# A change to a kernel

A Trainium2 kernel in raw Bass. Each change is traced through the code before it is run; then its result is given, and at the end why.

## The inputs

From the reference program:

~~~python
D_MODEL = 2048
BATCH = 1
SEQ = 512
DEPTH = 1
EPS = 1e-6
MLA_HEADS = 16
MLA_Q_RANK = 512
MLA_KV_RANK = 512
MLA_NOPE = 128
MLA_ROPE = 64
MLA_V = D_MODEL // MLA_HEADS
ROPE_THETA = 10000.0
Q_BLOCK = 128
GLA_HEADS = 4
GLA_DK = D_MODEL // 2 // GLA_HEADS
GLA_DV = D_MODEL // GLA_HEADS
GLA_GATE_RANK = 16
GLA_TAU = 16.0
GLA_CHUNK = 64
PEER_HEADS = 8
PEER_NKEYS = 128
PEER_N = PEER_NKEYS * PEER_NKEYS
PEER_DQ = 256
PEER_HALF = PEER_DQ // 2
PEER_TOPK = 16
PEER_TOKEN_BLOCK = 128
IN_SPLITS = (MLA_Q_RANK, MLA_KV_RANK, MLA_ROPE,
             GLA_HEADS * GLA_DK, GLA_HEADS * GLA_DK, GLA_HEADS * GLA_DV,
             GLA_GATE_RANK, GLA_HEADS * GLA_DV, D_MODEL, D_MODEL)
D_IN = 11344
kernel_name = 'hybrid_mla_gla_peer_block'
_drawn_inputs = setup_inputs
def setup_inputs(seed: int = 0) -> dict:
    key = jax.random.key(seed)
    ks = jax.random.split(key, 24)
    f32 = jnp.float32
    L, D = DEPTH, D_MODEL
    def nrm(k, shape, scale):
        return jax.random.normal(k, shape, f32) * scale
    def gain(k, shape):
        return 1.0 + 0.01 * jax.random.normal(k, shape, f32)
    x = jax.random.normal(ks[0], (BATCH, SEQ, D), f32)
    offset = jax.random.randint(ks[1], (BATCH, 1), 0, 4096, dtype=jnp.int32)
    positions = offset + jnp.arange(SEQ, dtype=jnp.int32)[None, :]
    return {
        'x': x,
        'positions': positions,
        'g_norm_mix': gain(ks[2], (L, D)),
        'w_in': nrm(ks[3], (L, D, D_IN), D ** -0.5),
        'b_gate': nrm(ks[4], (L, 2, D), 0.1),
        'g_cq': gain(ks[5], (L, MLA_Q_RANK)),
        'w_uq': nrm(ks[6], (L, MLA_Q_RANK, MLA_HEADS * (MLA_NOPE + MLA_ROPE)), MLA_Q_RANK ** -0.5),
        'g_ckv': gain(ks[7], (L, MLA_KV_RANK)),
        'w_ukv': nrm(ks[8], (L, MLA_KV_RANK, MLA_HEADS * (MLA_NOPE + MLA_V)), MLA_KV_RANK ** -0.5),
        'g_qn': gain(ks[9], (L, MLA_NOPE)),
        'g_qr': gain(ks[10], (L, MLA_ROPE)),
        'g_kn': gain(ks[11], (L, MLA_NOPE)),
        'g_kr': gain(ks[12], (L, MLA_ROPE)),
        'w_a2': nrm(ks[13], (L, GLA_GATE_RANK, GLA_HEADS * GLA_DK), GLA_GATE_RANK ** -0.5),
        'b_a': nrm(ks[14], (L, GLA_HEADS * GLA_DK), 0.1),
        'g_gla_out': gain(ks[15], (L, GLA_DV)),
        'w_out': nrm(ks[16], (L, D, D), D ** -0.5),
        'g_norm_ffn': gain(ks[17], (L, D)),
        'w_pq': nrm(ks[18], (L, D, PEER_HEADS * PEER_DQ), D ** -0.5),
        'sub_keys': nrm(ks[19], (L, PEER_HEADS, 2, PEER_NKEYS, PEER_HALF), PEER_HALF ** -0.5),
        'u_emb': nrm(ks[20], (L, PEER_N, D), D ** -0.5),
        'v_emb': nrm(ks[21], (L, PEER_N, D), 0.5),
    }
def setup_inputs(seed=0):
    import zlib
    import numpy as np
    out = dict(_drawn_inputs(seed))
    spreads = {}
    factors = {'g_norm_mix': 2.677,
     'g_cq': 36.245,
     'g_ckv': 39.652,
     'g_qn': 40.5,
     'g_qr': 57.795,
     'g_kn': 43.317,
     'g_kr': 64.0,
     'g_gla_out': 122.108,
     'g_norm_ffn': 62.22}
    for name, (base, spread) in spreads.items():
        noise = np.random.default_rng([zlib.crc32(name.encode()), seed]).standard_normal(out[name].shape)
        drawn = base * np.exp(spread * noise) if base else spread * noise
        out[name] = __import__('jax').numpy.asarray(drawn.astype(out[name].dtype))
    for name, factor in factors.items():
        out[name] = (out[name] * factor).astype(out[name].dtype)
    return out
~~~

## The kernel

This version passes the check below. Parts that the changes do not touch are left out, as marked.

~~~python
from contextlib import ExitStack
import numpy as np
import concourse.bass as bass
from concourse import mybir
F32 = mybir.dt.float32
F32R = mybir.dt.float32r
I32 = mybir.dt.int32
U32 = mybir.dt.uint32
U8 = mybir.dt.uint8
ALU = mybir.AluOpType
ACT = mybir.ActivationFunctionType
AX_X = mybir.AxisListType.X
P = 128
D = 2048
S = 512
KC = D // P
TB = S // P
EPS = 1e-6
NOPE, ROPE = 128, 64
HEADS, GROUPS = 16, 4
HG = HEADS // GROUPS
LATENT = 512
LC = LATENT // P
DK, DV = 256, 512
DKC, DVC = DK // P, DV // P
# ... lines 26 to 31 stand in the diff
PRE_TILES = 2 * LC + 1
GROUP_TILES = 24
OUT_TILES = KC
ROUTE_TILES = KC
TILES = PRE_TILES + GROUPS * GROUP_TILES + OUT_TILES + ROUTE_TILES
PROJ_USES = ["q0", "q1", "nq0", "q2", "nq1", "q3", "nq2", "qpe0", "nq3", "qpe1", "nqpe0",
# ... lines 38 to 40 left out
WIDE_USES = ([f"v{i}" for i in range(4)] + [f"s{i}" for i in range(16)]
             + [f"gv{i}" for i in range(4)] + [f"go{i}" for i in range(4)])
SIDE_USES = ([f"pt{i}" for i in range(16)] + [f"kt{i}" for i in range(3)]
             + ["lvd"] + [f"lv{i}" for i in range(7)]
             + [f"st{b}{c}" for b in range(3) for c in range(2)] + ["no"])
PRE_USES = (["ssx"] + [f"c{i}" for i in range(4)] + ["ncq"] + [f"c{i}" for i in range(4, 8)]
            + ["nckv", "kpe", "nk", "kd", "kr"])
NORM_ORDER = ["q0", "q1", "q2", "q3", "qpe0", "qpe1", "k0", "k1", "k2", "k3"]
COLS = {}
def _columns():
# ... lines 51 to 57 stand in the diff
NCOLS = _columns()
class Ring:
    def __init__(self, banks, full, free):
        self.banks, self.full, self.free = banks, full, free
    def pos(self, n, it=0, per=0):
        r = len(self.banks)
        assert per % r == 0
        return n % r, n // r + it * (per // r)
class Chain:
    def __init__(self, eng, sem):
        self.eng, self.sem, self.base, self.k = eng, sem, 0, 0
# ... lines 69 to 75 left out
    def leave(self, count):
        assert self.k == self.saved[1], f"chain of {self.k} steps"
        self.base, self.k = self.saved[0] + count * self.saved[1], 0
def build(nc, a):
    ctx = ExitStack()
    with ctx:
        def sem(name):
            return ctx.enter_context(nc.semaphore(name))
        base = 16512
        KB = 1024
        def at(name, shape, off, dt=F32):
            return nc.alloc_sbuf_tensor_at(name, shape, dt, offset=base + off)
        W0 = 0
        H0 = 48 * KB
        C0 = H0 + 64 * KB
# ... lines 91 to 93 left out
        G0 = A0 + 2 * KB
        X0 = G0 + 8 * KB
# ... lines 96 to 111 left out
        ident = at("ident", [P, P], E0)
# ... lines 113 to 135 left out
        turn = at("turn", [P, S], C0 + 4 * KB)
        red = at("red", [P, 2, S], C0 + 6 * KB)
        lv_wide = at("lv_wide", [P, 8, P], C0 + 12 * KB)
        qT = at("qT", [P, HG, S], X0)
        kT = at("kT", [P, HG, S], X0 + 8 * KB)
        qpe = at("qpe", [P, 2, S], X0 + 16 * KB)
        v_tok = at("v_tok", [P, TB, HG * P], X0 + 20 * KB)
        n_r = at("n_r", [P, 2, S], X0 + 28 * KB)
        n_t = at("n_t", [P, S], X0 + 32 * KB)
        n_sq = at("n_sq", [P, 2, S], X0 + 34 * KB)
        probs = at("probs", [P, 3, S], X0 + 28 * KB)
        probsT = at("probsT", [P, 2, S], X0 + 34 * KB)
        gq = at("gq", [P, DKC, S], X0)
        zb = at("zb", [P, DKC, S], X0 + 4 * KB)
        sq4 = at("sq4", [P, 4, S], X0)
        gk = at("gk", [P, DKC, S], X0 + 8 * KB)
        state = at("state", [P, DKC, DV], X0 + 8 * KB)
        gv = at("gv", [P, TB, DV], X0 + 12 * KB)
        kf = at("kf", [P, DKC, S], X0 + 20 * KB)
        ef = at("ef", [P, DKC, S], X0 + 24 * KB)
        goT = at("goT", [P, DVC, S], X0 + 20 * KB)
        qf = at("qf", [P, DKC, S], X0 + 28 * KB)
        sig = at("sig", [P, 2, S], X0 + 32 * KB)
        ktok = at("ktok", [P, 3, DK], X0 + 36 * KB)
        m_raw = at("m_raw", [P, KC, S], X0)
        x2T = at("x2T", [P, KC, S], X0)
        b_r = at("b_r", [P, S], X0 + 32 * KB)
# ... lines 163 to 169 stand in the diff
        cand = at("cand", [P, TB, TOPK, TOPK], M0)
        hot = at("hot", [P, TB, TOPK, TOPK], M0)
        gates = at("gates", [P, TB * PH * TOPK], M0 + 4 * KB)
        top_s = at("top_s", [P, 2, TB, TOPK], M0 + 6 * KB)
        top_i = at("top_i", [P, 2, TB, TOPK], M0 + 6 * KB + 512, U32)
# ... lines 175 to 179 left out
        ids = at("ids", [P, TB * PH * TOPK + TOPK], A0 - 64, I32)
        u_buf = [at(f"u_buf{i}", [P, D], W0 + 8 * KB * i) for i in range(4)]
        v_buf = [at(f"v_buf{i}", [P, D], W0 + 8 * KB * (4 + i)) for i in range(4)]
        h2_cur = at("h2_cur", [P, D], W0 + 64 * KB)
        x2_cur = at("x2_cur", [P, KC, P], W0 + 72 * KB)
        y_out = at("y_out", [P, D], W0 + 80 * KB)
# ... lines 186 to 191 stand in the diff
        bank = [ctx.enter_context(nc.psum_tensor(f"bank{i}", [P, 512], F32)) for i in range(8)]
        full = [sem(f"bank{i}_full") for i in range(8)]
        free = [sem(f"bank{i}_free") for i in range(8)]
        proj = Ring(bank[0:2], full[0:2], free[0:2])
        wide = Ring(bank[2:6], full[2:6], free[2:6])
        side = Ring(bank[6:8], full[6:8], free[6:8])
        PB, WB, SB = len(PRE_USES), 0, 0
        NP, NW, NS = len(PROJ_USES), len(WIDE_USES), len(SIDE_USES)
        PX, SX = PB + GROUPS * NP, GROUPS * NS
        def P_(name, g):
            return proj.pos(PB + PROJ_USES.index(name), g, NP)
        def W_(name, g):
            return wide.pos(WIDE_USES.index(name), g, NW)
# ... lines 205 to 208 left out
        def opened(eng, ring, pos):
            eng.wait_ge(ring.free[pos[0]], pos[1] + 1)
            return ring.banks[pos[0]]
        def filled(eng, ring, pos):
            eng.wait_ge(ring.full[pos[0]], pos[1] + 1)
            return ring.banks[pos[0]]
        def fill(ins, ring, pos):
            ins.then_inc(ring.full[pos[0]], 1)
        def release(ins, ring, pos):
            ins.then_inc(ring.free[pos[0]], 1)
        def evacuated(eng, ring, pos):
            eng.wait_ge(ring.free[pos[0]], pos[1] + 2)
        const_in = sem("const_in")
        x_loaded = [sem(f"x_loaded{i}") for i in range(4)]
        pool_stop = sem("pool_stop")
# ... lines 224 to 271 left out
        scores_used = sem("scores_used")
# ... lines 273 to 275 left out
        ids_ready = sem("ids_ready")
        idu_ready = sem("idu_ready")
        idv_ready = sem("idv_ready")
        u_in = [sem(f"u_in{i}") for i in range(4)]
        v_in = [sem(f"v_in{i}") for i in range(4)]
        dot_done = sem("dot_done")
        gelu_done = sem("gelu_done")
        wts_ready = sem("wts_ready")
        diag_ready = sem("diag_ready")
        row_added = sem("row_added")
        x2_cut = sem("x2_cut")
        acc_full = sem("acc_full")
        q_exp = sem("q_exp")
# ... lines 289 to 294 stand in the diff
        def col(name, i=0, rows=P, start=0):
            c = COLS[name][0] + i
            return cols[start:start + rows, c:c + 1]
        block = ctx.enter_context(nc.Block())
        @block.sync
        def _(sp):
            sp.dma_start(cols[:, 0:NCOLS], a["cols"]).then_inc(const_in, 16)
            sp.dma_start(ones[:, :], a["ones"]).then_inc(const_in, 16)
            for c in range(4):
                sp.dma_start(x_in[:, 4 * c:4 * c + 4, :], a["xT"][:, 4 * c:4 * c + 4, :]).then_inc(x_loaded[c], 16)
            sp.dma_start(pos_i[:, :], a["positions"].broadcast_to([P, S])).then_inc(const_in, 16)
            for t, name in ((ident, "ident"), (causal, "causal"), (pair_ones, "pair_ones"), (rot, "rot"),
                            (dup, "dup"), (rot_dup, "rot_dup"), (lv_wide, "lv_mask"), (iota, "iota")):
                flat = t[:, :] if len(t.shape) == 2 else t[:, :, :]
                sp.dma_start(flat, a[name]).then_inc(const_in, 16)
            for t in range(2):
                sp.dma_start(w_raw[t][:, :], a["w_tiles"][t]).then_inc(w_loaded[t], 16)
            with sp.Fori(1, TILES // 2) as j:
                for t in range(2):
                    sp.wait_ge(w_split, 2 * j + t - 1)
                    src = a["w_tiles"][bass.ds(2 * j + t, 1), :, :].rearrange("a p n -> (a p) n")
# ... lines 316 to 321 stand in the diff
            times_one = ones[:, :].unsqueeze(1).broadcast_to([P, D // P, P])
            def split(t, buf, loads, first=False):
                pool.wait_ge(w_loaded[buf], loads)
                if not first:
                    pool.wait_ge(w_begun, t)
                    apart(pool, pool_stop)
# ... lines 328 to 334 left out
            with pool.Fori(1, TILES // 2) as j:
# ... lines 336 to 338 left out
            def gather(table, buf, which, r, s, landed, used, credit):
                pool.wait_ge(used, s * TOPK + r + credit - 3)
                apart(pool, pool_stop)
                pool.indirect_dma_start(buf[r % 4][:, :], None, table,
                                        bass.IndirectOffsetOnAxis(which[:, r:r + 1], 0)).then_inc(landed[r % 4], 16)
            filled(pool, side, side.pos(SX + KC + ROUTE_TILES - 1))
            pool.wait_ge(idu_ready, 1)
            for r in range(TOPK):
                gather(a["u_emb"], u_buf, id_u[:, 0, :], r, 0, u_in, dot_done, DOT_CREDIT)
            def both(s, par):
                pool.wait_ge(idu_ready, s + 1)
                pool.wait_ge(idv_ready, s)
                for r in range(TOPK):
# ... lines 352 to 364 stand in the diff
                pe.sem_inc(free[i], 1)
            mm = nc.tensor.matmul
            def three(out, lhs, rhs, first, last, begins=False):
                ins = mm(out, lhs[0], rhs[0], start=first, stop=False)
                if begins:
                    ins.then_inc(w_begun, 1)
                mm(out, lhs[0], rhs[1], start=False, stop=False)
                return mm(out, lhs[1], rhs[0], start=False, stop=last)
# ... lines 373 to 384 left out
            for k in range(KC):
                pe.wait_ge(x_squared, k + 1)
                last = mm(ps[:, :], ones[:, :], x_sq[:, k, :], start=k == 0, stop=k == KC - 1)
# ... lines 388 to 409 left out
            with pe.Fori(0, GROUPS) as g:
# ... lines 411 to 564 left out
                for b in range(TB):
# ... lines 566 to 577 left out
                    if b < 3:
                        evacuated(pe, side, S_(f"kt{b}", g))
                        for c in range(DKC):
                            ps = opened(pe, side, S_(f"st{b}{c}", g))
                            fill(mm(ps[:, :], ktok[:, b, c * P:(c + 1) * P], gv[:, b, :], start=True, stop=True),
# ... lines 583 to 586 left out
                for e in range(DVC):
                    last = mm(ps[:, :], ones[:, :], sq4[:, e, :], start=e == 0, stop=e == DVC - 1)
# ... lines 589 to 593 left out
            T3 = PRE_TILES + GROUPS * GROUP_TILES
            pe.wait_ge(m_lo, 1)
            with pe.Fori(0, OUT_TILES // 2) as j:
# ... lines 597 to 599 left out
            pe.wait_ge(x2_squared, OUT_TILES)
            ps = opened(pe, proj, pos)
            for k in range(KC):
                last = mm(ps[:, :], ones[:, :], x2_sq[:, k, :], start=k == 0, stop=k == KC - 1)
            fill(last, proj, pos)
            for k in range(KC):
# ... lines 606 to 612 stand in the diff
            pe.wait_ge(h2_lo, KC)
            pe.wait_ge(keys_in, 16)
            with pe.Fori(0, PH) as j:
                for i in range(2):
                    pos = proj.pos(P4 + i, j, 2)
                    project(proj, pos, T4 + 2 * j + i, (T4 + i) % 2)
                    evacuated(pe, proj, pos)
                    sp_ = side.pos(S4 + i, j, 2)
                    ps = opened(pe, side, sp_)
                    pe.wait_ge(keys_in, 16)
                    for b in range(TB):
                        last = mm(ps[:, b * KEYS:(b + 1) * KEYS], q_pq[:, b * P:(b + 1) * P],
                                  keysT[:, bass.ds(2 * j + i, 1), :].rearrange("p a n -> p (a n)"), start=True, stop=True)
                    fill(last, side, sp_)
# ... lines 627 to 652 stand in the diff
            A = nc.scalar.activation
            def rsqrt(out, ps, n):
                link(A(out, ps, ACT.Ln, scale=1.0 / n, bias=EPS))
                return A(out, out, ACT.Exp, scale=-0.5)
            for k in range(KC):
# ... lines 658 to 664 left out
            rsqrt(pr[:, :], ps[:, :], D).then_inc(rs_ready, 1)
            for k in range(KC):
                act.wait_ge(h_ready, k + 1)
                A(h_hi[:, k, :], x_in[:, k, :], ACT.Copy).then_inc(hi_ready, 1)
            act.wait_ge(lo_ready, KC)
            def latent_out(j):
                ps = filled(act, proj, R_(f"c{j}"))
                A(c_sq[:, j, :], ps[:, :], ACT.Square).then_inc(latent_squared, 1)
                release(A(c_raw[:, j, :], ps[:, :], ACT.Copy), proj, R_(f"c{j}"))
# ... lines 674 to 678 left out
            def latent_hi(n0):
                for k in range(LC):
                    act.wait_ge(h_ready, KC + n0 + k + 1)
                    A(lat_hi[:, n0 + k, :], c_raw[:, n0 + k, :], ACT.Copy).then_inc(hi_ready, 1)
# ... lines 683 to 700 left out
            with act.Fori(0, GROUPS) as g:
                link.enter(g, LINKS_ACT)
                act.dma_start(w_a2[ROPE:ROPE + GATE_RANK, :],
                              a["w_a2"][bass.ds(g, 1), :, :].rearrange("a r n -> (a r) n")).then_inc(wa2_in, 16)
# ... lines 705 to 772 left out
                A(kf[:, :, :], kf[:, :, :], ACT.Exp, scale=1.0 / TAU).then_inc(tail_exp, 1)
# ... lines 774 to 779 left out
                def level_exp(i):
                    act.wait_ge(diff_ready, g * 7 + i + 1)
                    A(ef[:, :, :], ef[:, :, :], ACT.Exp, scale=1.0 / TAU).then_inc(diff_exp, 1)
# ... lines 783 to 802 left out
                A(ef[:, :, :], zb[:, :, :], ACT.Exp, scale=1.0 / TAU).then_inc(q_exp, 1)
# ... lines 804 to 821 left out
                act.dma_start(a["m_scratch"][:, bass.ds(g * HG, HG), :], merged[:, :, :]).then_inc(merged_out, 16)
                act.wait_ge(merged_out, 16 * g + 16)
                link.leave(GROUPS)
            act.dma_start(m_raw[:, :, :], a["m_scratch"]).then_inc(m_loaded, 16)
            act.wait_ge(m_loaded, 16)
            for k in range(0, KC, 4):
                A(h_hi[:, k:k + 4, :], m_raw[:, k:k + 4, :], ACT.Copy).then_inc(hi_ready, 1)
            act.wait_ge(m_lo, 1)
            act.dma_start(x2T[:, :, :], a["xT"]).then_inc(x_again, 16)
            with act.Fori(0, OUT_TILES // 2) as j:
                for i in range(2):
                    evacuated(act, proj, proj.pos(PX + i, j, 2))
                    A(x2_sq[:, bass.ds(2 * j + i, 1), :], x2T[:, bass.ds(2 * j + i, 1), :], ACT.Square).then_inc(x2_squared, 1)
            ps = filled(act, proj, proj.pos(PX + OUT_TILES))
            rsqrt(b_r[:, :], ps[:, :], D).then_inc(rs_ready, 1)
            for k in range(KC):
                act.wait_ge(h2_ready, k + 1)
# ... lines 839 to 846 stand in the diff
            act.sem_inc(scores_used, 1)
            with act.Fori(0, PH) as j:
                for i in range(2):
                    pos = proj.pos(P4 + i, j, 2)
                    ps = filled(act, proj, pos)
                    release(A(q_pq[:, :], ps[:, :], ACT.Copy), proj, pos)
                    sp_ = side.pos(S4 + i, j, 2)
                    ps = filled(act, side, sp_)
                    if i == 0:
                        act.wait_ge(scores_used, j + 1)
# ... lines 857 to 873 stand in the diff
                last.then_inc(acc_free, 1)
# ... lines 875 to 880 stand in the diff
            V = nc.vector
            stt, tt, ts = V.scalar_tensor_tensor, V.tensor_tensor, V.tensor_scalar
            def newton(ring, pos, ps, n, r, t, count):
                dve.wait_ge(rs_ready, count)
                release(ts(t, ps, 1.0 / n, EPS, ALU.mult, ALU.add), ring, pos)
                evacuated(dve, ring, pos)
                link(tt(t, t, r, ALU.mult))
                link(tt(t, t, r, ALU.mult))
                link(stt(out=t, in0=t, scalar=3.0, in1=r, op0=ALU.subtract, op1=ALU.mult))
            dve.wait_ge(const_in, 16 * N_CONST)
            link(V.tensor_copy(lv_mask[:, :, :], lv_wide[:, :, :]))
            first_bias, on = COLS["b_a"][0], COLS["g_on"][0]
            link(ts(cols[:, 0:first_bias], cols[:, 0:first_bias], -0.5, None, ALU.mult))
            link(ts(cols[:, on:on + DVC], cols[:, on:on + DVC], -0.25, None, ALU.mult))
            ga = COLS["b_ga"][0]
            link(ts(cols[:, ga:ga + 2 * KC], cols[:, ga:ga + 2 * KC], 0.5, None, ALU.mult))
            gf = COLS["g_ffn"][0]
            link(ts(cols[:, gf:gf + KC], cols[:, gf:gf + KC], -0.5, None, ALU.mult))
            two_pi = 2.0 * np.pi
            c1 = 6.28125
            c2 = float(np.round((two_pi - c1) * 2.0 ** 17) / 2.0 ** 17)
            c3 = two_pi - c1 - c2
            magic = 1.5 * 2.0 ** 23
            link(V.tensor_copy(ang[:, :], pos_i[:, :]))
            link(ts(ang[:, :], ang[:, :], col("inv_freq"), None, ALU.mult))
            for i, (quarter, shift) in enumerate(((0.0, 0.0), (0.25, np.pi / 2))):
# ... lines 907 to 950 left out
            tt(kpe[:, :], kpe[:, :], pt_[:, :], ALU.add).then_inc(kpe_ready, 1)
            link(V.memset(attT[:, :, :], 0.0))
            with dve.Fori(0, GROUPS) as g:
# ... lines 954 to 957 left out
                for use in PROJ_USES[:PROJ_USES.index("o0")]:
# ... lines 959 to 969 left out
                    elif use.startswith("rq"):
# ... lines 971 to 975 left out
                        tt(qpe[:, i, :], qpe[:, i, :], n_t[:, :], ALU.add).then_inc(q_roped, 1)
                        dve.wait_ge(q_roped, g * 2 + i + 1)
                def row_max(i):
# ... lines 979 to 981 left out
                    ts(small[:, 1, i:i + 1], small[:, 0, i:i + 1], -SCORE_SCALE, None, ALU.mult).then_inc(neg_max, 1)
# ... lines 983 to 1010 left out
                tt(kf[:, :, :], kf[:, :, :], gk[:, :, :], ALU.mult).then_inc(kdec_ready, 1)
# ... lines 1012 to 1018 left out
                def decay_factors(i):
# ... lines 1020 to 1024 left out
                    tt(o[:, :, 1, :], v[:, :, 1, :], mid, ALU.subtract).then_inc(diff_ready, 1)
# ... lines 1026 to 1028 left out
                    tt(qf[:, :, :], gq[:, :, :], ef[:, :, :], ALU.mult).then_inc(level_ready, 1)
                    dve.wait_ge(level_ready, g * 7 + i + 1)
                def gate_mla(j):
                    evacuated(dve, proj, P_(f"ga{j}", g))
                    stt(out=merged[:, j, :], in0=sig[:, j % 2, :], scalar=1.0, in1=merged[:, j, :],
                        op0=ALU.add, op1=ALU.mult).then_inc(gate_used, 1)
# ... lines 1035 to 1043 left out
                tt(qf[:, :, :], gq[:, :, :], ef[:, :, :], ALU.mult).then_inc(qdec_ready, 1)
# ... lines 1045 to 1063 left out
                for j in range(4):
# ... lines 1065 to 1069 left out
                    tt(goT[:, j, :], goT[:, j, :], sig[:, j % 2, :], ALU.mult).then_inc(gate_used, 1)
                for j in range(4):
                    evacuated(dve, proj, P_(f"gb{j}", g))
                    dve.wait_ge(gate_used, g * 12 + 8 + j)
                    stt(out=goT[:, j, :], in0=sig[:, j % 2, :], scalar=1.0, in1=goT[:, j, :],
                        op0=ALU.add, op1=ALU.mult).then_inc(gate_used, 1)
# ... lines 1076 to 1096 left out
            for k in range(KC + 1):
# ... lines 1098 to 1103 left out
                if k:
                    split_lo(h_lo[:, k - 1, :], h2_tmp[:, (k - 1) % 4, :], h_hi[:, k - 1, :], H3 + 4 + k).then_inc(h2_lo, 1)
# ... lines 1106 to 1119 left out
            S4 = SX + KC
            with dve.Fori(0, PH) as j:
                link.enter(j, DVE_ROUTE_LINKS)
                for i in range(2):
# ... lines 1124 to 1127 left out
                    else:
                        last.then_inc(scores_used, 1)
                        dve.wait_ge(scores_used, j + 2)
                link(V.tensor_copy(top_f[:, :, :, :], top_i[:, :, :, :]))
                for b in range(TB):
                    last = tt(cand[:, b, :, :], top_s[:, 0, b, :].unsqueeze(2).broadcast_to([P, TOPK, TOPK]),
                              top_s[:, 1, b, :].unsqueeze(1).broadcast_to([P, TOPK, TOPK]), ALU.add)
                link(last)
                link(top16(best_s, best_j, lambda b: cand[:, b, :, :].rearrange("p a c -> p (a c)")))
                tt(top_s[:, 0, :, :], best_s[:, :, :], best_s[:, :, 0:1].broadcast_to([P, TB, TOPK]),
                   ALU.subtract).then_inc(best_off, 1)
                link(ts(j_u[:, 0, :, :], best_j[:, :, :], 4, None, ALU.logical_shift_right))
                link(ts(j_u[:, 1, :, :], best_j[:, :, :], 15, None, ALU.bitwise_and))
                link(V.tensor_copy(j_f[:, :, :, :], j_u[:, :, :, :]))
                flat = hot[:, :, :, :].rearrange("p b k c -> p (b k) c")
                for i in range(2):
                    jf = j_f[:, i, :, :].rearrange("p b k -> p (b k)")
                    link(tt(flat, jf.unsqueeze(2).broadcast_to([P, TB * TOPK, TOPK]),
                            iota[:, :].unsqueeze(1).broadcast_to([P, TB * TOPK, TOPK]), ALU.is_equal))
                    link(tt(hot[:, :, :, :], hot[:, :, :, :],
                            top_f[:, i, :, :].unsqueeze(2).broadcast_to([P, TB, TOPK, TOPK]), ALU.mult))
                    link(V.tensor_reduce(jf, flat, AX_X, ALU.add))
                out = ids[:, 0:TB * PH * TOPK].rearrange("p (b h k) -> p b h k", h=PH, k=TOPK)[:, :, bass.ds(j, 1), :]
                stt(out=out, in0=j_f[:, 0, :, :].unsqueeze(2), scalar=float(KEYS), in1=j_f[:, 1, :, :].unsqueeze(2),
                    op0=ALU.mult, op1=ALU.add).then_inc(ids_ready, 1)
                dve.wait_ge(best_exp, j + 1)
                link(V.tensor_reduce(sums[:, :], top_s[:, 0, :, :], AX_X, ALU.add))
                link(V.reciprocal(sums[:, :], sums[:, :]))
                out = gates[:, :].rearrange("p (b h k) -> p b h k", h=PH, k=TOPK)[:, :, bass.ds(j, 1), :]
                tt(out, top_s[:, 0, :, :].unsqueeze(2), sums[:, :].unsqueeze(2).unsqueeze(3).broadcast_to([P, TB, 1, TOPK]),
                   ALU.mult).then_inc(routed, 1)
                dve.wait_ge(routed, j + 1)
                link.leave(PH)
# ... lines 1161 to 1167 stand in the diff
                with dve.Fori(0, PH // 2) as hp:
                    for i in range(2):
                        s = t * PH + hp * 2 + i
                        dve.wait_ge(row_added, s * TOPK + TOPK)
                        V.tensor_copy(id_v[:, i, :], ids[:, bass.ds(s * TOPK, TOPK)]).then_inc(idv_ready, 1)
                        V.tensor_copy(id_u[:, 1 - i, :], ids[:, bass.ds(s * TOPK + TOPK, TOPK)]).then_inc(idu_ready, 1)
                        for r in range(TOPK):
                            dve.wait_ge(u_in[r % 4], 16 * (s * 4 + r // 4 + 1))
                            V.tensor_tensor_reduce(u_buf[r % 4][:, :], u_buf[r % 4][:, :], h2_cur[:, :], 1.0, 0.0,
# ... lines 1177 to 1183 stand in the diff
    i = np.arange(P)
    half = ROPE // 2
    rot = np.zeros((P, P), np.float32)
    for m in range(P):
        if m % ROPE < half:
# ... lines 1189 to 1191 left out
    lv = np.zeros((P, 8, P), np.float32)
# ... lines 1193 to 1196 left out
    eye = np.eye(P, dtype=np.float32)
    top = np.arange(P)[:, None] < ROPE
    return {
        "ones": np.ones((P, P), np.float32),
        "ident": eye,
        "causal": np.where(i[None, :] <= i[:, None], 0.0, NEG).astype(np.float32),
        "pair_ones": (i[:, None] // ROPE == i[None, :] // ROPE).astype(np.float32),
        "rot": rot,
        "dup": ((i[:, None] == i[None, :] % ROPE) & top).astype(np.float32),
        "rot_dup": np.where(top, np.concatenate([rot[:, :ROPE], rot[:, :ROPE]], axis=1), 0.0).astype(np.float32),
        "lv_mask": lv,
        "iota": np.tile(np.arange(TOPK, dtype=np.float32), (P, 1)),
    }
def layout(inp):
    f = {k: np.asarray(v) for k, v in inp.items()}
    x = np.ascontiguousarray(f["x"][0].T.reshape(KC, P, S).transpose(1, 0, 2))
    def feature_tiles(w):
        n = w.shape[1] // P
        return w.reshape(KC, P, n, P).transpose(2, 1, 0, 3).reshape(n, P, D)
    def latent_tile(w):
        w = np.concatenate([w, np.zeros((w.shape[0], 512 - w.shape[1]), w.dtype)], axis=1)
        return w.reshape(LC, P, 512).transpose(1, 0, 2).reshape(1, P, D)
    w_in, w_uq, w_ukv = f["w_in"][0], f["w_uq"][0], f["w_ukv"][0]
    at = np.cumsum([0, 512, 512, 64, 1024, 1024, 2048, 16, 2048, 2048, 2048])
    part = [w_in[:, at[i]:at[i + 1]] for i in range(10)]
    cq, ckv, kpe, gq, gk, gv, alr, og, ga, gb = part
    small = np.concatenate([kpe, alr, np.zeros((D, P - 80), w_in.dtype)], axis=1)
    tiles = [feature_tiles(cq), feature_tiles(ckv), feature_tiles(small)]
    uq = w_uq.reshape(512, HEADS, NOPE + ROPE)
    ukv = w_ukv.reshape(512, HEADS, NOPE + P)
    for g in range(GROUPS):
        h = slice(HG * g, HG * g + HG)
        tiles += [latent_tile(uq[:, h, :NOPE].reshape(512, -1)), latent_tile(uq[:, h, NOPE:].reshape(512, -1)),
                  latent_tile(ukv[:, h, :NOPE].reshape(512, -1)), latent_tile(ukv[:, h, NOPE:].reshape(512, -1))]
        tiles += [feature_tiles(gq[:, DK * g:DK * g + DK]), feature_tiles(gk[:, DK * g:DK * g + DK])]
        v = gv[:, DV * g:DV * g + DV]
        tiles.append(v.reshape(4, 4, P, DV).transpose(0, 2, 1, 3).reshape(4, P, D))
        tiles += [feature_tiles(m[:, 512 * g:512 * g + 512]) for m in (ga, og, gb)]
    tiles += [feature_tiles(f["w_out"][0]), feature_tiles(f["w_pq"][0])]
    def columns(v):
        return v.reshape(-1, P).T
    inv_freq = (10000.0 ** (-np.arange(0, ROPE, 2) / ROPE)).astype(np.float32)
# ... lines 1239 to 1245 stand in the diff
        "w_tiles": np.concatenate(tiles, axis=0),
        "cols": np.ascontiguousarray(np.concatenate(cols, axis=1)),
# ... lines 1248 to 1253 stand in the diff
    return arrays
def kernel(**inputs):
    import concourse.bacc as bacc
    from concourse.bass_utils import run_bass_kernel_spmd
    arrays = layout(inputs)
    nc = bacc.Bacc("TRN2", target_bir_lowering=False, num_devices=1)
# ... lines 1260 to 1265 stand in the diff
    return r.results[0]["y"].reshape(1, S, D)
~~~

## The check

Each version is built for the chip and then run in the instruction-level simulator with its race detector on. The run must end, and the outputs must be finite and agree with the reference within bounds. A version can fail by a data race, a semaphore race, a deadlock, NaN or inf, wrong values, a read of memory that it has not written, or a refusal by the build. The simulator fills memory that was never written with NaN and refuses most reads of bytes that still belong to an earlier tile.

## Change 1, to the kernel above

~~~diff
--- before.py
+++ after.py
@@ -26,6 +26,9 @@
 GATE_RANK = 16
 TAU = 16.0
 PH, KEYS, TOPK = 8, 128, 16
+GB = 2
+DB = TB - GB
+DT = DB * P
 NEG = -1.0e30
 SCORE_SCALE = float(NOPE + ROPE) ** -0.5
 LEVELS = [64, 32, 16, 8, 4, 2, 1]
@@ -51,7 +54,7 @@
     at = 0
     for name, n in (("g_mix", KC), ("g_cq", LC), ("g_ckv", LC), ("g_qn", 1), ("g_qr", 1), ("g_kn", 1),
                     ("g_kr", 1), ("b_a", GROUPS * DKC), ("g_on", DVC), ("b_ga", KC), ("b_gb", KC),
-                    ("g_ffn", KC), ("inv_freq", 1)):
+                    ("g_ffn", KC), ("inv_freq", 1), ("token", DB)):
         COLS[name] = (at, n)
         at += n
     return at
@@ -163,7 +166,8 @@
         b_t = at("b_t", [P, S], X0 + 34 * KB)
         x2_sq = at("x2_sq", [P, KC, S], C0)
         h2_tmp = at("h2_tmp", [P, 4, S], G0)
-        h2_tok = at("h2_tok", [P, TB, D], C0)
+        h2_tok = at("h2_tok", [P, GB, D], C0)
+        h2T = at("h2T", [P, KC, DT], C0 + GB * 8 * KB)
         keysT = at("keysT", [P, KC, P], G0)
         q_pq = at("q_pq", [P, S], X0 + 32 * KB)
         sc = at("sc", [P, 2, TB, KEYS], X0 + 34 * KB)
@@ -186,6 +190,11 @@
         diag = at("diag", [P, 4, P], W0 + 88 * KB)
         id_u = at("id_u", [P, 2, TOPK], W0 + 90 * KB, I32)
         id_v = at("id_v", [P, 2, TOPK], W0 + 90 * KB + 128, I32)
+        id_e = at("id_e", [P, 2, TOPK], W0 + 90 * KB + 640, I32)
+        ut_buf = [at(f"ut_buf{i}", [P, D], W0 + (96 + 8 * i) * KB) for i in range(2)]
+        v_sum = at("v_sum", [P, D], G0)
+        a_out = at("a_out", [P, 4, DT], X0 + 32 * KB)
+        place = at("place", [P, DB * PH * TOPK + TOPK], X0 + 32 * KB + 16 * DT, I32)
         dots = at("dots", [P, 2, TOPK], W0 + 90 * KB + 256)
         acts = at("acts", [P, 2, TOPK], W0 + 90 * KB + 384)
         wts = at("wts", [P, 2, TOPK], W0 + 90 * KB + 512)
@@ -289,6 +298,18 @@
         acc_free = sem("acc_free")
         y_stored = sem("y_stored")
         N_CONST = 11
+        ut_in = [sem("ut_in0"), sem("ut_in1")]
+        dense_done = sem("dense_done")
+        dense_out = sem("dense_out")
+        a_sent = [sem(f"a_sent{i}") for i in range(4)]
+        el_in = [sem("el_in0"), sem("el_in1")]
+        place_ready = sem("place_ready")
+        dve_rows = sem("dve_rows")
+        sum_ready = sem("sum_ready")
+        DVE_RANK = 3
+        SG, ST = GB * PH, TB * PH
+        PER = KEYS // SG
+        DENSE_CREDIT = 4
         DOT_CREDIT, ROW_CREDIT = 4, 2 * TOPK
         def apart(eng, stop):
             eng.sem_inc(stop, 1)
@@ -316,6 +337,27 @@
                     sp.dma_start(w_raw[t][:, :], src).then_inc(w_loaded[t], 16)
             sp.wait_ge(w_split, TILES - 2)
             sp.dma_start(w_raw[0][:, :], a["w_tiles"][TILES - 1]).then_inc(w_loaded[0], 16)
+            def u_tile(i, b):
+                src = a["uT_tiles"][bass.ds(i, 1), :, :].rearrange("a p n -> (a p) n")
+                sp.dma_start(ut_buf[b % 2][:, :], src).then_inc(ut_in[b % 2], 16)
+            def store(i, b):
+                sp.wait_ge(dense_out, i + 1 + DENSE_CREDIT)
+                dst = a["a_scratch"][bass.ds(i, 1), :, :].rearrange("a p n -> (a p) n")
+                sp.dma_start(dst, a_out[:, b, :]).then_inc(a_sent[b], 16)
+            filled(sp, side, side.pos(SX + KC + ROUTE_TILES - 1))
+            for i in range(4):
+                if i >= 2:
+                    sp.wait_ge(dense_done, i - 1)
+                u_tile(i, i)
+                if i >= 2:
+                    store(i - 2, i - 2)
+            with sp.Fori(1, KEYS // 4) as j:
+                for b in range(4):
+                    sp.wait_ge(dense_done, 4 * j + b - 1)
+                    u_tile(4 * j + b, b)
+                    store(4 * j + b - 2, (b + 2) % 4)
+            for i in (KEYS - 2, KEYS - 1):
+                store(i, i % 4)
         @block.gpsimd
         def _(pool):
             pool.wait_ge(const_in, 16 * N_CONST)
@@ -352,13 +394,43 @@
                     gather(a["u_emb"], u_buf, id_u[:, par, :], r, s, u_in, dot_done, DOT_CREDIT)
                     gather(a["v_emb"], v_buf, id_v[:, 1 - par, :], r, s - 1, v_in, row_added, ROW_CREDIT)
             both(1, 1)
-            with pool.Fori(0, TB * PH // 2 - 1) as j:
+            with pool.Fori(0, SG // 2 - 1) as j:
                 both(2 * j + 2, 0)
                 both(2 * j + 3, 1)
-            s = TB * PH - 1
-            pool.wait_ge(idv_ready, s + 1)
+            def v_row(s, par, r, shared=False):
+                if shared and r % 4 == DVE_RANK:
+                    pool.wait_ge(dve_rows, (s - SG) * (TOPK // 4) + r // 4 + 1)
+                gather(a["v_emb"], v_buf, id_v[:, par, :], r, s, v_in, row_added, ROW_CREDIT)
+            def chosen_begin(s):
+                pool.wait_ge(place_ready, s - SG + 1)
+                pool.wait_ge(gelu_done, s - 1)
+                apart(pool, pool_stop)
+            def chosen(par, r):
+                pool.indirect_dma_start(dots[:, par, r:r + 1], None, a["a_flat"],
+                                        bass.IndirectOffsetOnAxis(id_e[:, par, r:r + 1], 0)).then_inc(el_in[par], 16)
+            pool.wait_ge(idv_ready, SG)
+            for r in range(TOPK // 2):
+                v_row(SG - 1, 1, r)
+            for b in range(4):
+                pool.wait_ge(a_sent[b], 16 * KEYS // 4)
+            chosen_begin(SG)
             for r in range(TOPK):
-                gather(a["v_emb"], v_buf, id_v[:, 1, :], r, s, v_in, row_added, ROW_CREDIT)
+                chosen(0, r)
+            for r in range(TOPK // 2, TOPK):
+                v_row(SG - 1, 1, r)
+            def chosen_and_v(s, par):
+                chosen_begin(s + 1)
+                pool.wait_ge(idv_ready, s + 1)
+                for r in range(TOPK):
+                    chosen(1 - par, r)
+                    v_row(s, par, r, shared=True)
+            with pool.Fori(0, DB * PH // 2 - 1) as j:
+                chosen_and_v(SG + 2 * j, 0)
+                chosen_and_v(SG + 2 * j + 1, 1)
+            chosen_and_v(ST - 2, 0)
+            pool.wait_ge(idv_ready, ST)
+            for r in range(TOPK):
+                v_row(ST - 1, 1, r, shared=True)
         @block.tensor
         def _(pe):
             for i in range(8):
@@ -606,7 +678,7 @@
                 pe.wait_ge(h2_ready, k + 1)
                 pos = side.pos(SX + k)
                 ps = opened(pe, side, pos)
-                for b in range(TB):
+                for b in range(GB):
                     last = nc.tensor.transpose(ps[:, b * P:(b + 1) * P], h2_tmp[:, k % 4, b * P:(b + 1) * P], ident[:, :])
                 fill(last, side, pos)
             T4, P4, S4 = T3 + OUT_TILES, PX + OUT_TILES + 1, SX + KC
@@ -627,26 +699,65 @@
             for b in range(4):
                 uses = (P4 + ROUTE_TILES) // 2 if b < 2 else GROUPS * NW // 4
                 pe.wait_ge(free[b], uses + 1)
+            for b in range(4, 6):
+                pe.wait_ge(free[b], GROUPS * NW // 4 + 1)
+            for b in range(6, 8):
+                pe.wait_ge(free[b], (S4 + ROUTE_TILES) // 2 + 1)
             pe.sem_inc(acc_free, 1)
             pe.sem_inc(row_added, ROW_CREDIT)
-            with pe.Fori(0, TB) as t:
+            pe.sem_inc(dense_out, DENSE_CREDIT)
+            def dense(i, q):
+                pe.wait_ge(dense_out, i + 1)
+                pe.wait_ge(ut_in[q % 2], (i - q) * 8 + 16 * (q // 2 + 1))
+                for k in range(KC):
+                    last = mm(bank[4 + q % 4][:, 0:DT], ut_buf[q % 2][:, k * P:(k + 1) * P], h2T[:, k, :],
+                              start=k == 0, stop=k == KC - 1)
+                last.then_inc(dense_done, 1)
+            def block_begin(t):
                 pe.wait_ge(acc_free, t + 1)
                 pe.wait_ge(x2_cut, t + 1)
                 for k in range(KC):
-                    last = mm(bank[k // 4][:, (k % 4) * P:(k % 4 + 1) * P], x2_cur[:, k, :], ident[:, :],
-                              start=k % 4 == 0, stop=False, skip_group_check=True)
+                    mm(bank[k // 4][:, (k % 4) * P:(k % 4 + 1) * P], x2_cur[:, k, :], ident[:, :],
+                       start=k % 4 == 0, stop=False, skip_group_check=True)
+            def step(s, with_dense, shared=False):
+                for r in range(TOPK):
+                    if shared and r % 4 == DVE_RANK:
+                        continue
+                    if with_dense and r * PER % TOPK == 0:
+                        dense((s + 1) * PER + r * PER // TOPK, r * PER // TOPK)
+                    pe.wait_ge(diag_ready, s * TOPK + r + 1)
+                    pe.wait_ge(v_in[r % 4], 16 * (s * 4 + r // 4 + 1))
+                    for c in range(4):
+                        last = mm(bank[c][:, :], diag[:, r % 4, :], v_buf[r % 4][:, c * 512:(c + 1) * 512],
+                                  start=False, stop=True, skip_group_check=True)
+                    last.then_inc(row_added, 2 if shared and r % 4 == DVE_RANK - 1 else 1)
+            def shared_block_end(t):
+                pe.wait_ge(sum_ready, t - GB + 1)
+                for c in range(4):
+                    last = mm(bank[c][:, :], ident[:, :], v_sum[:, c * 512:(c + 1) * 512],
+                              start=False, stop=True, skip_group_check=True)
+                last.then_inc(acc_full, 1)
+            def block_end(t):
+                pe.wait_ge(row_added, t * PH * TOPK + PH * TOPK + ROW_CREDIT)
+                pe.sem_inc(acc_full, 1)
+            for q in range(PER):
+                dense(q, q)
+            for t in range(GB):
+                block_begin(t)
+                ahead = PH // 2 - (t == GB - 1)
+                with pe.Fori(0, ahead) as hp:
+                    for i in range(2):
+                        step(t * PH + hp * 2 + i, True)
+                if t == GB - 1:
+                    step(SG - 2, True)
+                    step(SG - 1, False)
+                block_end(t)
+            with pe.Fori(GB, TB) as t:
+                block_begin(t)
                 with pe.Fori(0, PH // 2) as hp:
                     for i in range(2):
-                        s = t * PH + hp * 2 + i
-                        for r in range(TOPK):
-                            pe.wait_ge(diag_ready, s * TOPK + r + 1)
-                            pe.wait_ge(v_in[r % 4], 16 * (s * 4 + r // 4 + 1))
-                            for c in range(4):
-                                last = mm(bank[c][:, :], diag[:, r % 4, :], v_buf[r % 4][:, c * 512:(c + 1) * 512],
-                                          start=False, stop=True, skip_group_check=True)
-                            last.then_inc(row_added, 1)
-                pe.wait_ge(row_added, t * PH * TOPK + PH * TOPK + ROW_CREDIT)
-                pe.sem_inc(acc_full, 1)
+                        step(t * PH + hp * 2 + i, False, shared=True)
+                shared_block_end(t)
         @block.scalar
         def _(act):
             link = Chain(act, act_chain)
@@ -839,8 +950,10 @@
                 A(h_hi[:, k, :], h2_tmp[:, k % 4, :], ACT.Copy).then_inc(hi_ready, 1)
                 pos = side.pos(SX + k)
                 ps = filled(act, side, pos)
-                release(A(h2_tok[:, :, k * P:(k + 1) * P], ps[:, :].rearrange("p (b f) -> p b f", f=P), ACT.Copy), side, pos)
+                A(h2T[:, k, :], h2_tmp[:, k % 4, GB * P:], ACT.Copy)
+                release(A(h2_tok[:, :, k * P:(k + 1) * P], ps[:, 0:GB * P].rearrange("p (b f) -> p b f", f=P), ACT.Copy), side, pos)
             act.wait_ge(h2_lo, KC)
+            evacuated(act, side, side.pos(SX + KC - 1))
             act.dma_start(keysT[:, :, :], a["keysT"]).then_inc(keys_in, 16)
             T3 = PRE_TILES + GROUPS * GROUP_TILES
             P4, S4 = PX + OUT_TILES + 1, SX + KC
@@ -857,17 +970,28 @@
                     release(A(sc[:, i, :, :], ps[:, :].rearrange("p (b n) -> p b n", n=KEYS), ACT.Copy), side, sp_)
                 act.wait_ge(best_off, j + 1)
                 A(top_s[:, 0, :, :], top_s[:, 0, :, :], ACT.Exp).then_inc(best_exp, 1)
-            with act.Fori(0, TB) as t:
+            act.wait_ge(scores_used, PH + 1)
+            AHEAD = PER - 2
+            def dense_copy(i, b, sent):
+                act.wait_ge(dense_done, i + 1)
+                if sent is not None:
+                    act.wait_ge(a_sent[b], sent)
+                A(a_out[:, b, :], bank[4 + b][:, 0:DT], ACT.Copy).then_inc(dense_out, 1)
+            def block_begin(t):
                 A(x2_cur[:, :, :], x2T[:, :, bass.ds(t * P, P)], ACT.Copy).then_inc(x2_cut, 1)
-                with act.Fori(0, PH // 2) as hp:
-                    for i in range(2):
-                        s = t * PH + hp * 2 + i
-                        act.wait_ge(dot_done, s * TOPK + TOPK + DOT_CREDIT)
-                        A(acts[:, i, :], dots[:, i, :], ACT.Gelu).then_inc(gelu_done, 1)
-                        act.wait_ge(wts_ready, s + 1)
-                        for r in range(TOPK):
-                            act.wait_ge(row_added, s * TOPK + r + ROW_CREDIT - 3)
-                            A(diag[:, r % 4, :], ident[:, :], ACT.Copy, scale=wts[:, i, r:r + 1]).then_inc(diag_ready, 1)
+            def weights(s, i, tiles, shared=False):
+                act.wait_ge(wts_ready, s + 1)
+                for r in range(TOPK):
+                    if shared and r % 4 == DVE_RANK:
+                        continue
+                    act.wait_ge(row_added, s * TOPK + r + ROW_CREDIT - 3)
+                    A(diag[:, r % 4, :], ident[:, :], ACT.Copy, scale=wts[:, i, r:r + 1]).then_inc(
+                        diag_ready, 2 if shared and r % 4 == DVE_RANK - 1 else 1)
+                    if r % 2 and r // 2 < tiles:
+                        n = AHEAD + r // 2
+                        dense_copy(s * PER + n, n % 4, (s * PER // 4 + n // 4) * 16 if isinstance(s, int)
+                                   else s * (PER * 4) + n // 4 * 16)
+            def block_end(t):
                 act.wait_ge(acc_full, t + 1)
                 for c in range(4):
                     last = A(y_out[:, c * 512:(c + 1) * 512], bank[c][:, :], ACT.Copy)
@@ -875,6 +999,30 @@
                 act.wait_ge(acc_free, t + 2)
                 act.dma_start(a["out"][bass.ds(t * P, P), :], y_out[:, :]).then_inc(y_stored, 16)
                 act.wait_ge(y_stored, 16 * t + 16)
+            def gathered_step(s, i, tiles):
+                act.wait_ge(dot_done, s * TOPK + TOPK + DOT_CREDIT)
+                A(acts[:, i, :], dots[:, i, :], ACT.Gelu).then_inc(gelu_done, 1)
+                weights(s, i, tiles)
+            for i in range(AHEAD):
+                dense_copy(i, i % 4, 16 * (i // 4) if i >= 4 else None)
+            for t in range(GB):
+                block_begin(t)
+                with act.Fori(0, PH // 2 - (t == GB - 1)) as hp:
+                    for i in range(2):
+                        gathered_step(t * PH + hp * 2 + i, i, PER)
+                if t == GB - 1:
+                    gathered_step(SG - 2, 0, PER)
+                    gathered_step(SG - 1, 1, 2)
+                block_end(t)
+            with act.Fori(GB, TB) as t:
+                block_begin(t)
+                with act.Fori(0, PH // 2) as hp:
+                    for i in range(2):
+                        s = t * PH + hp * 2 + i
+                        act.wait_ge(el_in[i], 16 * TOPK * ((t - GB) * (PH // 2) + hp + 1))
+                        A(acts[:, i, :], dots[:, i, :], ACT.Gelu).then_inc(gelu_done, 1)
+                        weights(s, i, 0, shared=True)
+                block_end(t)
         @block.vector
         def _(dve):
             link = Chain(dve, dve_chain)
@@ -1161,7 +1309,12 @@
             dve.wait_ge(ids_ready, PH)
             dve.sem_inc(dot_done, DOT_CREDIT)
             V.tensor_copy(id_u[:, 0, :], ids[:, 0:TOPK]).then_inc(idu_ready, 1)
-            with dve.Fori(0, TB) as t:
+            for b in range(DB):
+                chosen_ids = ids[:, (GB + b) * PH * TOPK:(GB + b + 1) * PH * TOPK]
+                link(ts(place[:, b * PH * TOPK:(b + 1) * PH * TOPK], chosen_ids, float(DT), col("token", b),
+                        ALU.mult, ALU.add))
+            link(V.memset(place[:, DB * PH * TOPK:], 0))
+            with dve.Fori(0, GB) as t:
                 link.enter(t, 1)
                 link(V.tensor_copy(h2_cur[:, :], h2_tok[:, bass.ds(t, 1), :].rearrange("p a n -> p (a n)")))
                 apart(dve, dve_stop)
@@ -1177,7 +1330,42 @@
                                                    ALU.mult, ALU.add, dots[:, i, r:r + 1]).then_inc(dot_done, 1)
                         dve.wait_ge(gelu_done, s + 1)
                         tt(wts[:, i, :], acts[:, i, :], gates[:, bass.ds(s * TOPK, TOPK)], ALU.mult).then_inc(wts_ready, 1)
-                link.leave(TB)
+                link.leave(GB)
+            dve.wait_ge(ids_ready, PH)
+            V.tensor_copy(id_e[:, 0, :], place[:, 0:TOPK]).then_inc(place_ready, 1)
+            dve.sem_inc(dve_rows, 1)
+            def chosen_step(n, i):
+                s = SG + n
+                dve.wait_ge(row_added, s * TOPK + TOPK)
+                V.tensor_copy(id_v[:, i, :], ids[:, bass.ds(s * TOPK, TOPK)]).then_inc(idv_ready, 1)
+                V.tensor_copy(id_e[:, 1 - i, :], place[:, bass.ds(n * TOPK + TOPK, TOPK)]).then_inc(place_ready, 1)
+                dve.wait_ge(gelu_done, s + 1)
+                tt(wts[:, i, :], acts[:, i, :], gates[:, bass.ds(s * TOPK, TOPK)], ALU.mult).then_inc(wts_ready, 1)
+            def add_rows(n, i):
+                dve.wait_ge(wts_ready, SG + n + 1)
+                for k in range(TOPK // 4):
+                    r = 4 * k + DVE_RANK
+                    dve.wait_ge(v_in[DVE_RANK], 16 * ((SG + n) * 4 + k + 1))
+                    dve.wait_ge(dve_rows, n * (TOPK // 4) + k + 1)
+                    stt(out=v_sum[:, :], in0=v_buf[DVE_RANK][:, :], scalar=wts[:, i, r:r + 1], in1=v_sum[:, :],
+                        op0=ALU.mult, op1=ALU.add).then_inc(dve_rows, 1)
+            chosen_step(0, 0)
+            for b in range(DB):
+                if b:
+                    dve.wait_ge(acc_full, GB + b)
+                link(V.memset(v_sum[:, :], 0.0))
+                last_block = b == DB - 1
+                with dve.Fori(0, PH // 2 - last_block) as hp:
+                    for i in range(2):
+                        n = b * PH + 1 + hp * 2 + i
+                        chosen_step(n, 1 - i)
+                        add_rows(n - 1, i)
+                if last_block:
+                    chosen_step(DB * PH - 1, 1)
+                    add_rows(DB * PH - 2, 0)
+                    add_rows(DB * PH - 1, 1)
+                dve.wait_ge(dve_rows, (b + 1) * PH * (TOPK // 4) + 1)
+                dve.sem_inc(sum_ready, 1)
 DVE_GROUP_LINKS = 84
 DVE_ROUTE_LINKS = 27
 def constants():
@@ -1239,7 +1427,8 @@
     cols = [columns(f["g_norm_mix"][0]), columns(f["g_cq"][0]), columns(f["g_ckv"][0]), columns(f["g_qn"][0]),
             columns(np.tile(f["g_qr"][0], 2)), columns(f["g_kn"][0]), columns(np.tile(f["g_kr"][0], 2)),
             columns(f["b_a"][0]), columns(f["g_gla_out"][0]), columns(f["b_gate"][0, 0]), columns(f["b_gate"][0, 1]),
-            columns(f["g_norm_ffn"][0]), columns(np.tile(inv_freq, 4))]
+            columns(f["g_norm_ffn"][0]), columns(np.tile(inv_freq, 4)),
+            columns(np.arange(DT, dtype=np.float32))]
     arrays = {
         "xT": x,
         "positions": f["positions"].reshape(1, S),
@@ -1248,6 +1437,7 @@
         "w_a2": np.ascontiguousarray(f["w_a2"][0].reshape(GATE_RANK, GROUPS, DK).transpose(1, 0, 2)),
         "keysT": np.ascontiguousarray(f["sub_keys"][0].reshape(KC, KEYS, P).transpose(2, 0, 1)),
         "u_emb": f["u_emb"][0],
+        "uT_tiles": np.ascontiguousarray(f["u_emb"][0].reshape(KEYS, P, KC, P).transpose(0, 3, 2, 1)).reshape(KEYS, P, D),
         "v_emb": f["v_emb"][0],
     }
     arrays.update(constants())
@@ -1260,6 +1450,9 @@
     aps = {n: nc.dram_tensor(f"in_{n}", v.shape, mybir.dt.from_np(v.dtype), kind="ExternalInput").ap()
            for n, v in arrays.items()}
     aps["m_scratch"] = nc.dram_tensor("m_scratch", [P, KC, S], F32, kind="Internal").ap()
+    scratch = nc.dram_tensor("a_scratch", [KEYS, P, DT], F32, kind="Internal").ap()
+    aps["a_scratch"] = scratch
+    aps["a_flat"] = scratch.rearrange("a p n -> (a p n)").unsqueeze(1)
     aps["out"] = nc.dram_tensor("y", [S, D], F32, kind="ExternalOutput").ap()
     build(nc, aps)
     r = run_bass_kernel_spmd(nc, [{f"in_{n}": v for n, v in arrays.items()}], core_ids=[0])
~~~

### Trace

1. The hunks, in order.
- Constants: `GB = 2`, `DB = 2`, `DT = 256`.
- `_columns`: adds `("token", DB)`, so NCOLS goes from 89 to 91.
- Buffers: `h2_tok` shrinks to 16 KB at C0, `h2T` takes C0+16 KB. New: `id_e`, `ut_buf`, `v_sum` (G0), `a_out` and `place` (X0+32 KB up).
- Semaphores: `ut_in`, `dense_done`, `dense_out`, `a_sent`, `el_in`, `place_ready`, `dve_rows`, `sum_ready`. SG=16, ST=32, PER=8, DVE_RANK=3.
- sync: streams 128 `uT_tiles` and stores 128 tiles to `a_scratch`.
- gpsimd: gathered steps for s<16, then element gathers into `dots` mixed with `v_emb` gathers.
- tensor: two transposes per chunk, `dense` matmuls on banks 4-7, shared rows skipped on PE.
- scalar: copies `h2T`, `dense_copy`, split `weights`, new block structure.
- vector: `place`, `chosen_step`, `add_rows`, `v_sum`.
- host: token columns, `uT_tiles`, scratch tensors.

2. Space and aliases. `ut_buf` occupies W0+96..112 KB, which ends at C0. That is the region from H0, and its first load follows `filled(sp, side, side.pos(SX + KC + ROUTE_TILES - 1))`, as the u gathers do. `id_e` at 90 KB+640 follows `wts`, which ends at 512+128=640. `a_out` is 4 KB at X0+32 KB and overlays `q_pq` and half of `sc`. `place` is 272*4=1088 B at X0+36 KB and overlays `sc`. ACT writes `a_out` only after `act.wait_ge(scores_used, PH + 1)`, which the eighth DVE read of `sc` completes. DVE writes `place` after its own reads. Closed. The width of `cols` is declared in lines left out.

3. `h2T` and `h2_tmp`. ACT reads `h2_tmp[:, k % 4, GB * P:]` just before the releasing copy. Does `keysT` (G0) overwrite it too early? `evacuated(act, side, side.pos(SX + KC - 1))` waits for the later ACT copy, and the Trainium skill calls ScalarE's queue strict FIFO. The DVE wait before a slot of `h2_tmp` is rewritten stands in lines left out, so nothing is concluded there. `x2_sq` under `h2T` was consumed before `filled(act, proj, proj.pos(PX + OUT_TILES))`.

4. Dense numbers. `uT_tiles` is [key, d, chunk, expert], so `ut_buf[:, k*P:(k+1)*P]` is a [d, expert] stationary operand and the output is [expert, token]. The flat index is (128*i+expert)*256+token = id*256+token, and `place` computes id*256 plus `col("token", b)` = 128b+p. The greatest value is 16383*256+255 = 4194303, below 2^24, so fp32 holds it exactly. Output is 256 fp32 columns, within one bank. Banks 4-7 are drained by the two added `free` wait loops: 28+1 for 4-5, and (136+16+16)/2+1=85 for 6-7.

5. Dense schedule. PE `dense(i,q)` needs `dense_out` >= i+1, that is i-3 copies. First trip: dense 0..7 need at most 4 copies for `dense_out`, and 5 through store(4), which SP issues before u_tile(7), and ACT makes 6 ahead; copy 4 waits `a_sent[0]` >= 16, from store(0), issued after u_tile(2), which needs `dense_done` >= 1. Middle: at r=2m of step 0, dense(8+m) also needs u_tile(8+m), which SP issues after store(5+m); that needs copy 5+m, which ACT makes at r=2m-1. Diag 2m-1 needs only row 2m-5. No cycle. Last: step 14 runs dense 120..127, ACT copies 118..125 there and 126, 127 at r=1 and 3 of step 15. SP stores 126 and 127 after its loop. Each `a_sent[b]` reaches 32*16=512.

6. Start of the chosen steps. Pool gathers v rows 0..7 of step 15, then waits `a_sent` >= 512. Copies 126 and 127 need ACT only up to r=3 of step 15, whose diag slots need rows of step 14. That wait is met. `chosen_begin(16)` needs `place_ready` >= 1 and `gelu_done` >= 15; both come. Sixteen `chosen(0, r)` follow, so `el_in[0]` reaches 256, then v rows 8..15 of step 15. `dots[:, 0]` was last read by the GELU of step 14, which that gelu wait covers.

7. DVE at the same place. `place_ready` becomes 1 and `dve.sem_inc(dve_rows, 1)` sets `dve_rows` to 1. `chosen_step(0, 0)`: `row_added` >= 272 is step 14 finished after the credit of 32; `idv_ready` becomes 17, `place_ready` 2; `gelu_done` >= 17 is met once ACT finishes block 1 and uses `el_in[0]`. `wts_ready` becomes 17. Then `v_sum` is cleared. The loop begins with n=1: `chosen_step(n, 1 - i)` first, then `add_rows(n - 1, i)`.

8. Pool in its first shared step, `chosen_and_v(16, 0)`. `chosen_begin(17)` needs `place_ready` >= 2 and `gelu_done` >= 16; met. The body is, per r, `chosen(1 - par, r)` followed by `v_row(s, par, r, shared=True)`.
- r=0..2: v rows wait for rows of step 15; pass.
- r=3: `pool.wait_ge(dve_rows, (s - SG) * (TOPK // 4) + r // 4 + 1)` is 1; met by the credit. `row_added` >= 288 is all of step 15; met.
- r=4..6: need rows 0..2 of step 16 on PE. Diags 0..2 come from `wts_ready` 17; row 2 adds 2. Pass.
- r=7: `chosen(1, 7)` is issued, then the wait is `dve_rows` >= 2.

9. Can `dve_rows` reach 2? Apart from the credit, only the `stt` in `add_rows` raises it, and the first such call is `add_rows(0, 0)`. Before it DVE runs `chosen_step(1, 1)` whole. That one passes `row_added` >= 288, writes `id_v[1]` and `id_e[0]`, and then meets `dve.wait_ge(gelu_done, s + 1)` with s=17, so 18.

10. Can `gelu_done` reach 18? ACT's GELU of step 17 follows `act.wait_ge(el_in[i], 16 * TOPK * (... + hp + 1))`, i=1, hp=0: `el_in[1]` >= 256. That takes all sixteen `chosen(1, r)` of `chosen_and_v(16, 0)`. Pool has issued r=0..7, so at most 128 arrives; r=8..15 stand behind the wait at r=7.

11. Does ACT have another route? It is not even at that wait: in `weights(16, 0, 0, shared=True)` diag r=12 needs `row_added` real >= 256+9, that is row 8, and the v gather of row 8 also stands behind Pool's r=7. So two separate links close the cycle: Pool waits for DVE's first added row, DVE waits for GELU 17, GELU 17 waits for Pool's gathers. Sequencers execute their streams in order, so none of the three passes.

12. Could an extra credit exist? `gelu_done` is also waited as s+1 directly before `wts` reads `acts` in the gathered loop, where a spare credit would allow an unready read; the printed increments are one per GELU. `dve_rows` is a new semaphore and all its uses are in the diff. The cycle stands on every schedule.

13. Remaining places. `v_sum` at G0 overlays `keysT`, whose last reads precede the scores DVE consumed. `id_e` rewrites follow the gelu waits of the earlier step. `diag_ready` and `row_added` with +2 where r % 4 is 2 keep the count of 16 per step. Nothing found before the shared phase fails on the printed lines; the open points are the left-out `h2_tmp` wait of step 3 and the left-out width of `cols` of step 2.

14. Forecast: gathered blocks 0 and 1 complete, then in step 16 Pool stops at r=7 on `dve_rows` >= 2, DVE on `gelu_done` >= 18, and ACT on `row_added`. A certain deadlock outranks the possible fault at the unseen lines.

Verdict before the run: it deadlocks (chance of passing: 3 in 100).

### Result

The version deadlocked.

~~~text
DeadlockException: Deadlock detected!
simulate(): machine quiescent with 22 timeline(s) still parked — deadlock:
  Core 0: PL waits for DVE, DVE waits for ACT, ACT waits for PE, PE waits for PL.
  The program has branches, so an instruction said to be still to come may never run.
  Core 0: PL is stuck at I-1295 (RegisterAlu, just before kernel.py:384): dve_rows (Sem207) is 1 and must be >= 2. DVE I-9844 (TensorScalarPtr, kernel.py:1350) would add 1, but comes 4 instructions after I-9828, where DVE is stuck; 23 more instructions would add to it.
  Core 0: DVE is stuck at I-9828 (RegisterAlu, just before kernel.py:1343): gelu_done (Sem187) is 17 and must be >= 18. ACT I-8150 (Activation, kernel.py:1023) adds 1 on each pass of its loop, and ACT is stuck in that loop at I-8201; 1 more instruction would add to it.
  Core 0: ACT is stuck at I-8201 (Activation, kernel.py:988): row_added (Sem190) is 296 and must be >= 297. PE I-6374 (Matmult, kernel.py:731)
~~~

## Trying a fix

Steps 9 to 11 found this cycle: `dve_rows` 1 of 2, `gelu_done` 17 of 18, `row_added` 296 of 297. `add_rows` must precede the next GELU wait. Likewise GELU 24 follows `block_end(2)`, which needs `sum_ready`, so the wait must also follow that increment.

~~~diff
--- before.py
+++ after.py
@@ -1340,4 +1340,6 @@
                 V.tensor_copy(id_v[:, i, :], ids[:, bass.ds(s * TOPK, TOPK)]).then_inc(idv_ready, 1)
                 V.tensor_copy(id_e[:, 1 - i, :], place[:, bass.ds(n * TOPK + TOPK, TOPK)]).then_inc(place_ready, 1)
+            def weigh(n, i):
+                s = SG + n
                 dve.wait_ge(gelu_done, s + 1)
                 tt(wts[:, i, :], acts[:, i, :], gates[:, bass.ds(s * TOPK, TOPK)], ALU.mult).then_inc(wts_ready, 1)
@@ -1358,10 +1360,13 @@
                 with dve.Fori(0, PH // 2 - last_block) as hp:
                     for i in range(2):
-                        n = b * PH + 1 + hp * 2 + i
-                        chosen_step(n, 1 - i)
-                        add_rows(n - 1, i)
+                        n = b * PH + hp * 2 + i
+                        weigh(n, i)
+                        chosen_step(n + 1, 1 - i)
+                        add_rows(n, i)
                 if last_block:
+                    weigh(DB * PH - 2, 0)
                     chosen_step(DB * PH - 1, 1)
                     add_rows(DB * PH - 2, 0)
+                    weigh(DB * PH - 1, 1)
                     add_rows(DB * PH - 1, 1)
                 dve.wait_ge(dve_rows, (b + 1) * PH * (TOPK // 4) + 1)
~~~

Each step now runs `weigh(n)`, the index copies for n+1, then `add_rows(n)`, so no GELU wait stands before the rows or the `sum_ready` that it depends on. Both blocks still total 16 weights, 16 index copies and 64 DVE rows. Index and weight slots keep their GELU, row and `v_in` waits before reuse. The remaining risk is a data or semaphore race in the shared phase, which the deadlock kept from running; that seems the smaller chance. Chance of passing: 84 in 100.

The patched version passed the check.

The pass confirms that the whole shared phase runs through, the block boundary included, with no race reported and values within bounds; it was not run on a chip. The order cures the fault: GELU, copy and row counts stay as in the change, and the index copies for n+1 still precede `add_rows(n, i)`. It gives up only preparing the next step's weights ahead of the current rows. That the boundary alone would hang was read from the code, not run.

## Why change 1 failed

The rule is that a sequencer does not pass an unmet wait; it rests on the code's structure and the message. In a pipeline over several engines, an engine's share of step n must therefore not stand behind its wait for a result of step n+1 that needs that share. Before the change PE added every row, so DVE's GELU wait held back no row of an earlier step. A chip would hang too, since the cycle is made of real semaphore waits.

The same rule holds across a block: what ends a block, here `sum_ready`, must not stand behind a wait for the next block's first result when that result needs the end of the block, as it does here through `block_end(2)`. The loop of the failing version ran to n=8 inside block b=0, so the GELU wait of the next block came first. Starting each pass with `weigh(n, i)` keeps both orders. Moving only Pool's element gathers ahead would not suffice by the code (not run): the path through row 8 remains.

The trace in hindsight. The forecast was right; steps 8 to 11 decided it, and they hold. The failing run already settles steps 5 and 6: dense tiles, stores and the first sixteen element gathers ran through, since the stop lies in step 16. The `h2_tmp` wait of step 3 and the width of `cols` in step 2 rested on left-out lines; the patched version leaves both as they were and passes. The trace did not reach the second cycle at the block boundary, which the failing run never met and the patched version removes together with the first.

To carry over. When a row of work moves to another engine inside a software pipeline, check whether that engine's share of step n stands behind a wait for step n+1, and whether n+1 needs that share; test the block boundary as well.
